# A change to a kernel

A Trainium2 kernel in raw Bass. Each change is traced through the code before it is run; then its result is given, and at the end why.

## The inputs

From the reference program:

~~~python
D_MODEL = 1024
BATCH = 1
SEQ = 1024
DEPTH = 1
CHUNK = 64
PLE_DIM = 256
EPS = 1e-6
A_HEADS = 4
A_DK = 128
A_DV = 128
A_WIDTH = A_HEADS * A_DV
B_HEADS = 8
B_HD = 64
B_WIDTH = B_HEADS * B_HD
B_LEFT_CHUNKS = 8
B_BAND = (B_LEFT_CHUNKS + 1) * CHUNK
MAX_REL = 128
N_REL = 2 * MAX_REL + 1
D_FF = ((8 * D_MODEL // 3 + 255) // 256) * 256
IN_SIZES = (A_HEADS * A_DK, A_HEADS * A_DK, A_WIDTH, A_WIDTH,
            B_WIDTH, B_WIDTH, B_WIDTH,
            D_MODEL, D_MODEL)
D_IN = sum(IN_SIZES)
DEPTH_2 = 2
N_A = max(1, DEPTH_2 // 2)
N_B = DEPTH_2 - N_A
D_RNN = 1280
RNN_BLOCKS = 10
RNN_BW = D_RNN // RNN_BLOCKS
CONV_WIDTH = 4
LRU_C = 8.0
N_HEADS = 8
QK_NOPE = 128
QK_ROPE = 64
V_DIM = 128
KV_RANK = 256
Q_RANK = 384
ROPE_THETA = 10000.0
Q_BLOCK = 128
ATTN_SCALE = (QK_NOPE + QK_ROPE) ** -0.5
_drawn_inputs = setup_inputs
def setup_inputs(seed=0):
    out = dict(first_inputs(seed))
    for name, value in second_inputs(seed + 1).items():
        if name != "x":
            out[name + "_2"] = value
    return out
def setup_inputs(seed=0):
    import zlib
    import numpy as np
    out = dict(_drawn_inputs(seed))
    spreads = {}
    factors = {'norm_mix_g': 6.799,
     'hgrn_onorm_g': 8.0,
     'attn_qnorm_g': 8.0,
     'attn_knorm_g': 8.0,
     'attn_rel_bias': 6.69,
     'norm_ffn_g': 6.873,
     'norm_ple_g': 8.0,
     'norm_a_2': 6.205,
     'b_rg_2': 8.0,
     'b_ig_2': 8.0,
     'norm_kv_2': 8.0,
     'kv_norm_2': 8.0,
     'norm_b_2': 8.0,
     'q_norm_2': 8.0,
     'final_norm_2': 2.838}
    for name, (base, spread) in spreads.items():
        noise = np.random.default_rng([zlib.crc32(name.encode()), seed]).standard_normal(out[name].shape)
        drawn = base * np.exp(spread * noise) if base else spread * noise
        out[name] = __import__('jax').numpy.asarray(drawn.astype(out[name].dtype))
    for name, factor in factors.items():
        out[name] = (out[name] * factor).astype(out[name].dtype)
    return out
~~~

## The kernel

This version passes the check below. Parts that the changes do not touch are left out, as marked.

~~~python
import numpy as np
from contextlib import ExitStack
import concourse.bass as bass
from concourse import mybir
F32 = mybir.dt.float32
F32R = mybir.dt.float32r
ACT = mybir.ActivationFunctionType
ALU = mybir.AluOpType
AX = mybir.AxisListType
P = 128
D = 1024
S = 1024
HALF = 512
EPS = 1e-6
DC = D // P
# ... lines 16 to 23 left out
SCALE_C = float((128 + 64) ** -0.5)
NEG = -1e30
LEVELS = (64, 32, 16, 8, 4, 2, 1)
NT = S // P
# ... lines 28 to 41 left out
STAGE = {}
# ... lines 43 to 53 left out
K_UNIT = STAGE["uqr0"][0]
# ... lines 55 to 109 left out
def half_of(h):
    return slice(h * HALF, (h + 1) * HALF)
# ... lines 112 to 127 left out
def await_at_least(eng, semaphore, count):
    if not isinstance(count, int) or count > 0:
        eng.wait_ge(semaphore, count)
def fused_kernel(nc, a):
    ctx = ExitStack()
    with ctx:
        def sem(name):
            return ctx.enter_context(nc.semaphore(name))
        BASE = (nc.sbuf_base + 31) // 32 * 32
        REG = 32768
        def at(name, shape, off, dt=F32):
            return nc.alloc_sbuf_tensor_at(name, shape, dt, offset=BASE + off)
        def R(r, kib=0):
            return r * REG + kib * 1024
# ... lines 142 to 164 left out
        ps = ctx.enter_context(nc.psum_tensor("ps", [P, 8, HALF], F32))
# ... lines 166 to 201 left out
        blocks = {p: [at(f"h_ffn_{name}_{part}", [P, 4, HALF], R(r, k + 8 * i), F32R) for i, part in enumerate(("high", "low"))]
                  for p, name, r, k in ((1, "first_early", 0, 0), (2, "second_early", 0, 16), (5, "first_change", 1, 0), (3, "second_late", 1, 16),
                                        (6, "corner", 3, 0), (7, "late_change", 3, 16), (4, "corner_less_early", 4, 0))}
        raw_blocks = {p: at(f"h_ffn_{name}_raw", [P, 4, HALF], R(r, k + 8)) for p, name, r, k in
                      ((5, "first_change", 1, 0), (6, "corner", 3, 8), (7, "late_change", 3, 16), (4, "corner_less_early", 4, 0))}
        late_staged = at("w_staged_late", [P, 2, 1024], R(4, 16))
        slot_late = [at(f"w_{n}_late", [P, HALF], R(4, k), F32R) for n, k in (("high", 24), ("low", 26))]
        sums = at("weight_sums", [P, 2, HALF], R(4, 28))
        first_sums, corner_terms_sb = at("weight_sums_first", [P, 2, HALF], MISC + 16384), at("corner_terms", [P, 2, HALF], R(4, 28))
        gate_sq, first_copy, up_late = sq[:, 0], sq[:, 1, 0:HALF], sq[:, 1, HALF:S]
# ... lines 212 to 223 left out
        conv = at("rnn_conv", [P, S], MISC + 4096)
        convH, convL = at("rnn_conv_high", [P, S], MISC + 8192, F32R), at("rnn_conv_low", [P, S], R(4, 16), F32R)
        r_buf = at("rnn_r", [P, S], MISC + 12288)
        i_buf = at("rnn_i", [P, S], MISC + 16384)
        w_ri = at("rnn_gate_weights", [P, RB, 2 * P], R(4, 20))
        w_riH, w_riL = [at(f"rnn_gate_weights_{n}", [P, 2 * P], R(4, k), F32R) for n, k in (("high", 30), ("low", 31))]
# ... lines 230 to 236 left out
        k_rope = at("k_rope", [P, S], R(1, 24))
        rotate = at("rope_rotate", [P, P], R(1, 28))
        causal = at("causal_mask", [P, P], R(1, 28) + 512)
        causal_r = at("causal_mask_r", [P, P], R(1, 30), F32R)
        cos_sin = at("cos_sin", [P, 2, S], R(4, 24))
        latent_squares = at("latent_squares", [P, S], R(4, 28))
        cgate = full("mla_gate", 0)
        k_nopeH, k_nopeL = full("k_nope_high", 2, F32R, 0, 2), full("k_nope_low", 2, F32R, 8, 2)
        q_nopeH, q_nopeL = full("q_nope_high", 2, F32R, 16, 2), full("q_nope_low", 2, F32R, 24, 2)
        q_ropeS = full("q_rope_split", 3, F32R, 0, 2)
        v_mla = [at(f"v_mla{k}", [P, NT, 2 * P], R(*place)) for k, place in enumerate(((3, 8), (4, 16)))]
# ... lines 248 to 253 stand in the diff
        x5 = full("x_last", 3)
        out_sb = full("x_out", 4)
        s_load = [sem(f"unit_loaded{j}") for j in range(2)]
        s_value_load = sem("value_columns_loaded")
        s_split = sem("unit_split")
        s_mm = sem("tile_done")
        s_free = [sem(f"bank{b}_read") for b in range(4)]
# ... lines 261 to 272 left out
        s_bsq, s_bsum, s_bln, s_brstd, s_bn = [sem(f"head_norm_{n}") for n in ("square", "sum", "ln", "rstd", "done")]
# ... lines 274 to 295 left out
        s_c2, s_cs, s_crstd, s_cw, s_cwh, s_cwl = [sem(f"latent_{n}") for n in ("square", "sum", "rstd", "chain", "high", "low")]
        s_rot, s_kr, s_cg = sem("k_rotated"), sem("k_rope_chain"), sem("mla_gate_silu")
        s_rotq, s_rqe, s_qready = [sem(f"q_rope_{n}") for n in ("rotated", "chain", "ready")]
        s_pread, s_normed = sem("mla_projection_read"), sem("mla_probs_normed")
        s_krH, s_krL, s_qrH, s_qrL = [sem(f"{n}_rope_{part}") for n in "kq" for part in ("high", "low")]
        s_qnH = sem("nope_high")
        s_y7h, s_y7l = sem("mla_y_high"), sem("mla_y_low")
        class Continued:
            def __init__(self, semaphore, start):
                self.semaphore, self.start = semaphore, start
            def at(self, count):
                return self.semaphore, self.start + count
        weight_sum, weight_low = Continued(s_lD, 28), Continued(s_kb, 4)
        weight_high, copied = Continued(s_lE, 28), Continued(s_hOe, 16)
        product_done, result_read, result_scaled = Continued(s_hO, 16), Continued(s_lP, 36), Continued(s_lQ, 28)
# ... lines 311 to 316 stand in the diff
        block = ctx.enter_context(nc.Block())
        def base(stage):
            u0, t0, n, T, C = STAGE[stage]
            return u0, t0, n * T, MM_PER_UNIT // (2 * T)
        def mm_count(stage, item, h):
# ... lines 322 to 357 left out
        def _(sp):
# ... lines 359 to 399 left out
            def load_pair(n):
                if n == 1:
                    sp.wait_ge(s_mm, MM_PER_UNIT * FF_UNIT)
# ... lines 403 to 409 left out
            def store_act(m):
                sp.wait_ge(s_act, 2 * m + 2)
                sp.dma_start(act_scratch(m), tmp[:]).then_inc(act_stored.semaphore, 16)
# ... lines 413 to 435 left out
            for u in range(u0 + 2, u0 + 24):
                load_unit(u)
                if u == u0 + 9:
                    sp.wait_ge(s_mm, MM_PER_UNIT * (u0 + 8))
# ... lines 440 to 451 left out
        def _(pool):
            def split(i, j, loads_elsewhere=0):
                u = 2 * i + j
                pool.wait_ge(s_load[j], (i + (1 - loads_elsewhere)) * 16)
                if not (isinstance(i, int) and i == 0):
                    pool.wait_ge(s_mm, (u - 1) * MM_PER_UNIT)
# ... lines 458 to 503 left out
            def weight_summed(out, first, second, operation, done):
                if done:
                    pool.wait_ge(*weight_sum.at(done))
                nc.gpsimd.tensor_tensor(out, first, second, operation).then_inc(weight_sum.semaphore, 1)
            def weight_lowered(n, p):
                k = product_index(n, p)
                pool.wait_ge(*weight_high.at(k + 1))
                H, L = weight_slot(k)
                nc.gpsimd.tensor_tensor(L, weight_source(n, p), f32(H), ALU.subtract).then_inc(weight_low.semaphore, 1)
# ... lines 513 to 529 left out
            pool.wait_ge(s_mm, MM_PER_UNIT * (FF_UNIT - 1))
# ... lines 531 to 535 left out
            pool.wait_ge(s_mm, MM_PER_UNIT * FF_UNIT)
# ... lines 537 to 569 left out
            for u in range(K_UNIT, K_UNIT + 12):
                if (u - K_UNIT) % 3 == 2:
                    pool.wait_ge(s_value_load, 16 * ((u - K_UNIT) // 3 + 1))
                if u > K_UNIT and (u - K_UNIT) % 3 == 0:
                    pool.wait_ge(s_mm, MM_PER_UNIT * (u - 3) + MLA_COUNT[13])
                split_late(u // 2, u % 2)
            pool.wait_ge(s_mm, MM_PER_UNIT * (K_UNIT + 9) + MLA_COUNT[13])
            items_of(pool, LOADS, split_late, K_UNIT + 12)
        class Attention:
            def __init__(self, name, items, width, scale, probs, probsT):
                self.items, self.width, self.scale, self.probs, self.probsT = items, width, scale, probs, probsT
                (self.scored, self.negated, self.probed, self.transposed, self.copied, self.summed,
                 self.inverted, self.outL) = [
# ... lines 583 to 595 left out
            return near + far + ([j - 4] if nk == 5 else [])
        band = Attention("band", [(c, j, min(j + 1, 5)) for j in reversed(range(NT)) for c in range(4)], HD_B, 1.0, probs_b, probsT_b)
        s_sums, s_invT, s_inverse = sem("band_block_inverted"), sem("band_inverse_transposed"), sem("band_inverse_copied")
        mla = Attention("mla", [(h, j, j + 1) for h in range(8) for j in reversed(range(NT))], P, SCALE_C, probs_c, probsT_c)
        def mla_scores_of(n):
# ... lines 601 to 607 stand in the diff
        def _(pe):
            def tile(stage, i, j, slot, width, column, chunks, rhs, first_wait=None, between=None, low_chunk=None):
                u0, t0, _, inc = base(stage)
                def bank_read(h):
                    await_at_least(pe, s_free[bank_of(stage, j, h)], use_of(stage, i, j))
                def chunk(h, n, c, r, low_r=None):
                    low_r = r if low_r is None else low_r
                    bank, tok = bank_of(stage, j, h), half_of(h)
# ... lines 616 to 618 left out
                    nc.tensor.matmul(ps[:, bank], wH, rhs[0][:, r, tok], start=(n == 0), stop=False)
                    nc.tensor.matmul(ps[:, bank], wH, rhs[1][:, low_r, tok], start=False, stop=False)
                    last = nc.tensor.matmul(ps[:, bank], wL, rhs[0][:, r, tok], start=False, stop=last_chunk)
                    if last_chunk:
                        last.then_inc(s_mm, inc)
# ... lines 624 to 659 left out
            def projected(stage, t, h, first=0, last=DC):
                bank, tok, slot = projection_bank(stage, t, h), half_of(h), (STAGE[stage][0] + t) % 2
                if first == 0:
                    if h == 0:
                        pe.wait_ge(s_split, STAGE[stage][0] + t + 1)
                    if bank < 4:
                        await_at_least(pe, s_free[bank], use_of(stage, 0, t))
# ... lines 667 to 675 left out
                if last == DC:
                    done.then_inc(s_mm, 8)
# ... lines 678 to 694 left out
            for g in range(2):
# ... lines 696 to 718 left out
                for m in range(LEVEL_STEPS):
                    pe.wait_ge(s_lQ, LEVEL_STEPS * g + m + 1)
                    bank, size = level_bank(m), LEVELS[m // 2]
# ... lines 722 to 801 left out
            pe.wait_ge(s_bn, DC)
            def band_scores(p):
# ... lines 804 to 816 left out
                last.then_inc(band.scored, 1)
# ... lines 818 to 826 left out
            def band_values(p):
                c, j, nk = band.items[p]
                pe.wait_ge(band.copied, 2 * p + 2)
                await_at_least(pe, band.outL, p // 4)
# ... lines 831 to 872 left out
            def product(n, p):
                k = product_index(n, p)
                bank = product_bank(n, p)
# ... lines 876 to 892 left out
                if p == 4:
                    before_last.then_inc(s_mm, 2 * MM_PER_UNIT)
                last.then_inc(product_done.semaphore, 1)
# ... lines 896 to 921 left out
            def rnn_gates(n):
# ... lines 923 to 925 left out
                for g in range(2):
                    wH, wL = [w[:, g * P:(g + 1) * P] for w in (w_riH, w_riL)]
                    for h in range(2):
                        bank, tok = 4 + 2 * g + h, half_of(h)
                        nc.tensor.matmul(ps[:, bank], wH, convH[:, tok], start=True, stop=False)
                        nc.tensor.matmul(ps[:, bank], wH, convL[:, tok], start=False, stop=False)
                        nc.tensor.matmul(ps[:, bank], wL, convH[:, tok], start=False, stop=True).then_inc(s_ri, 1)
# ... lines 933 to 952 left out
            def latent(k):
                def hook():
                    pe.wait_ge(*latent_added.at(1 + 2 * k))
                    await_at_least(pe, s_crstd, 2 * k)
# ... lines 957 to 960 left out
            gemm("cgate", (h6H, h6L), None, latent(1))
            pe.wait_ge(s_cconst, 48)
            pe.wait_ge(s_ldone, 4)
            for h in range(2):
                nc.tensor.matmul(ps[:, 6 + h], rotate[:], tmp[:, half_of(h)], start=True, stop=True).then_inc(s_rot, 1)
            def mla_matmuls(m, i_tile, pitch, chunks, column, high_low, h):
                bank, slot = mla_bank(m), i_tile % 2
                H, L = high_low
                for c in range(chunks):
                    wH = w_high[:, slot, c * pitch + column:c * pitch + column + P]
                    wL = w_low[:, slot, c * pitch + column:c * pitch + column + P]
                    nc.tensor.matmul(ps[:, bank], wH, H[:, c, half_of(h)], start=(c == 0), stop=False)
                    nc.tensor.matmul(ps[:, bank], wH, L[:, c, half_of(h)], start=False, stop=False)
                    last = nc.tensor.matmul(ps[:, bank], wL, H[:, c, half_of(h)], start=False, stop=(c == chunks - 1))
                return last
            def mla_projection(m):
                p, i = m // 16, m % 16
                u0, bank = K_UNIT + 3 * p, mla_bank(m)
# ... lines 979 to 986 stand in the diff
                    pe.wait_ge(s_split, u0 + 1)
                    mla_matmuls(m, u0, P, 3, 0, (cqH, cqL), i).then_inc(s_mm, 8)
                elif i in (2, 4, 12, 13):
                    t, h = (0, i // 2 - 1) if i < 12 else (1, i - 12)
                    pe.wait_ge(s_split, u0 + 2)
                    mla_matmuls(m, u0 + 1, 2 * P, 3, t * P, (cqH, cqL), h).then_inc(s_mm, 4)
# ... lines 993 to 999 stand in the diff
                    mla_matmuls(m, u0 + 2, HALF, 2, t * P, (ckvH, ckvL), h).then_inc(s_mm, 2)
                else:
                    slot = (u0 + 2) % 2
                    for k in range(2):
                        tok = slice((2 * (i - 8) + k) * P, (2 * (i - 8) + k + 1) * P)
                        out = ps[:, bank, k * 2 * P:(k + 1) * 2 * P]
# ... lines 1006 to 1011 left out
                    last.then_inc(s_mm, 2)
            def mla_scores(n):
                H, j, nk = mla.items[n]
                e = H % 2
                if n % 8 < 2:
                    pe.wait_ge(s_pread, 12 if H == 0 else 16 * (H // 2) + (16 if e else 8))
                    pe.wait_ge(s_qrL, H + 1)
                    pe.wait_ge(s_krL, 1)
                await_at_least(pe, mla.probed, n - 1)
                queries = slice(j * P, (j + 1) * P)
                for b in range((nk + 3) // 4):
                    k0, k1 = b * HALF, min((b + 1) * HALF, nk * P)
                    bank = 2 * (n % 2) + b
                    out = ps[:, bank, 0:k1 - k0]
# ... lines 1026 to 1031 left out
                    if diagonal:
                        last = nc.tensor.matmul(ps[:, bank, k1 - k0 - P:k1 - k0], ident_r[:], causal_r[:], start=False, stop=True)
                last.then_inc(mla.scored, 1)
            def mla_transposed(n):
                nk = mla.items[n][2]
                pe.wait_ge(s_normed, n + 1)
                await_at_least(pe, mla.copied, n)
                for k in range(nk):
                    last = nc.tensor.transpose(transposed_flat[:, k * P:(k + 1) * P], mla.probs[:, n % 2, k * P:(k + 1) * P], ident[:])
                last.then_inc(mla.transposed, 1)
            def mla_values(n):
                H, _, nk = mla.items[n]
                if n % 16 == 0:
                    pe.wait_ge(s_pread, 16 * (n // 16) + 12)
                pe.wait_ge(mla.copied, n + 1)
                await_at_least(pe, mla.outL, n)
                for k in range(nk):
                    last = nc.tensor.matmul(ps[:, 6, 0:P], v_mla[H // 2 % 2][:, k, (H % 2) * P:(H % 2 + 1) * P],
                                            mla.probsT[:, n % 2, k * P:(k + 1) * P], start=(k == 0), stop=(k == nk - 1))
                last.then_inc(mla.summed, 1)
# ... lines 1052 to 1054 left out
            pe.wait_ge(s_kr, 2)
            mla_scores(0)
            mla_scores(1)
            for n in range(64):
                fillers = mla_fillers(n)
                mla_transposed(n)
                if len(fillers) == 2:
                    mla_projection(fillers[0])
                if n + 2 < 64:
                    mla_scores(n + 2)
# ... lines 1065 to 1071 stand in the diff
            gemm("wob", (y7H, y7L), lambda r: (s_y7l, r + 1), between_last=lambda: last_sum(0))
            last_sum(1)
        @block.scalar
        def _(act):
            def split_x(q, x, H, gain, ready=None, squares=True, late=0, n=DC):
                def chunk(i, j):
# ... lines 1078 to 1083 left out
                    if H is not None:
                        last = nc.scalar.activation(chunk_of(H, m), chunk_of(x, m), ACT.Copy, scale=vec[:, bass.ds(m + gain, 1)])
# ... lines 1086 to 1106 left out
            for m in range(DC):
                act.wait_ge((s_x if m % 2 else s_xe)[m // 2], 16)
                nc.scalar.activation(h1H[:, m], x1[:, m], ACT.Copy, scale=V(G_MIX + m)).then_inc(s_h, 1)
# ... lines 1110 to 1118 left out
            nc.scalar.activation(ident_r[:], ident[:], ACT.Copy).then_inc(s_ldone, 1)
# ... lines 1120 to 1162 left out
            for g in range(2):
# ... lines 1164 to 1166 left out
                for b in range(4):
                    act.wait_ge(s_iT, 4 * g + b + 1)
                    nc.scalar.activation(zi[:, b * 2 * CG:(b + 1) * 2 * CG], ps[:, 4 + b], ACT.Copy).then_inc(s_iTe, 1)
# ... lines 1170 to 1180 left out
                for b in range(4):
                    act.wait_ge(s_hT, 4 * g + b + 1)
                    nc.scalar.activation(k_end[:, b * 2 * CG:(b + 1) * 2 * CG], ps[:, 4 + b], ACT.Copy).then_inc(s_hTe, 1)
                if g == 0:
                    gate_silu(1)
                for c in range(NT):
                    part = slice(c * CG, (c + 1) * CG)
                    act.wait_ge(s_hO, NT * g + c + 1)
                    nc.scalar.activation(o_h[:, part], ps[:, 5, 0:CG], ACT.Copy, scale=float(P ** -0.5)).then_inc(s_hOe, 1)
# ... lines 1190 to 1195 left out
            def head_squares(c):
# ... lines 1197 to 1200 left out
                nc.scalar.activation(squares_high[:], tmp[:], ACT.Copy).then_inc(s_bsq, 1)
            def head_rstd(c):
                act.wait_ge(s_bsum, 2 * c + 2)
                await_at_least(act, s_bn, c)
                for h in range(2):
                    nc.scalar.activation(acc[:, half_of(h)], ps[:, 4 + h], ACT.Ln, bias=eps, scale=1.0 / HD_B).then_inc(s_bln, 1)
                for h in range(2):
                    act.wait_ge(s_bln, 2 * c + h + 1)
# ... lines 1209 to 1211 left out
            for c in range(DC):
                head_squares(c)
                head_rstd(c)
                if c < 4:
                    for t in (2 * c, 2 * c + 1):
                        act.wait_ge(s_vT, t + 1)
                        nc.scalar.activation(v_tok[:, t], ps[:, 6 + t % 2], ACT.Copy).then_inc(s_vt, 1)
            for h in range(2):
                act.wait_ge(s_gst[h], 16 * GATE_FIRST["gates1"])
            def inverse_copied(blocks_done):
                act.wait_ge(s_invT, blocks_done)
                await_at_least(act, band.outL, blocks_done - 1)
                nc.scalar.activation(inverse_sums[:].rearrange("p c t -> p (c t)"), ps[:, 4], ACT.Copy).then_inc(s_inverse, 1)
# ... lines 1225 to 1234 left out
            for m in range(4):
                nc.scalar.activation(oaH[:, m], oa[m // GH][:, m % GH], ACT.Copy).then_inc(s_oh, 1)
# ... lines 1237 to 1243 left out
            act.wait_ge(band.outL, NT)
            for m in range(4):
                nc.scalar.activation(obH[:, m], ob[:, m], ACT.Copy).then_inc(s_oh, 1)
# ... lines 1247 to 1249 left out
            act.wait_ge(s_mm, MM_PER_UNIT * STAGE["merge"][0])
# ... lines 1251 to 1256 left out
            def merged_high(i, j):
                m = 2 * i + j
                act.wait_ge(s_mg, m + 1)
                nc.scalar.activation(chunk_of(mgH, m), gate_in[:, j, 0], ACT.Copy).then_inc(s_mgh, 1)
# ... lines 1261 to 1269 left out
            def weight_heightened(n, p):
                k = product_index(n, p)
                if k < 4:
                    act.wait_ge(s_mm, MM_PER_UNIT * (FF_UNIT - 1 + k // 2))
                elif k == 4:
                    act.wait_ge(s_mm, MM_PER_UNIT * FF_UNIT)
# ... lines 1276 to 1281 left out
                nc.scalar.activation(weight_slot(k)[0], weight_source(n, p), ACT.Copy).then_inc(weight_high.semaphore, 1)
            def block_heightened(p, c, scale=1.0):
                H = blocks[p][0]
                act.wait_ge(*block_raw.at({5: c + 1, 6: 4 + 2 * c + 2, 7: 12 + 2 * c + 2, 4: 12 + 2 * c + 1}[p]))
                nc.scalar.activation(H[:, c], raw_blocks[p][:, c], ACT.Copy, scale=scale).then_inc(block_high.semaphore, 1)
            def first_copied(n):
                act.wait_ge(*(result_read.at(5 * n) if n else (s_l, 2 * DC)))
                act.wait_ge(*product_done.at(product_index(n, 1) + 1))
                nc.scalar.activation(first_copy, ps[:, product_bank(n, 1)], ACT.Copy).then_inc(copied.semaphore, 1)
            def up_copied(n):
# ... lines 1292 to 1294 left out
                nc.scalar.activation(up_late, ps[:, product_bank(n, 5)], ACT.Copy).then_inc(copied.semaphore, 1)
# ... lines 1296 to 1298 left out
            def corner_term_of(c, times):
# ... lines 1300 to 1302 left out
                nc.scalar.activation(corner_terms_sb[:, c % 2], x2[:, 4 + c, half_of(1)], ACT.Copy, scale=gain(4 + c)).then_inc(corner_term.semaphore, 1)
            for m in range(DC):
# ... lines 1305 to 1312 left out
                else:
                    nc.scalar.activation(blocks[3][0][:, m % 4], x2[:, m, half_of(1)], ACT.Copy, scale=gain(m)).then_inc(s_h, 1)
# ... lines 1315 to 1322 left out
            nc.scalar.activation(sq[:, 1], x2[:, DC - 1], ACT.Square).then_inc(corner_term.semaphore, 1)
# ... lines 1324 to 1377 left out
            def act_high(m):
                g, r = ff_group(m)
                act.wait_ge(*act_loaded(m))
                nc.scalar.activation(act_groups[g][0][:, r], act_raw[g][:, r], ACT.Copy).then_inc(s_acth, 1)
# ... lines 1382 to 1387 left out
            act.wait_ge(s_mm, mm_count("dn1", 7, 1))
            act.dma_start(p_in[:], a["pT"]).then_inc(s_x2, 16)
            act.wait_ge(s_x2, 32)
            for c in range(2):
                nc.scalar.activation(pH[:, c], p_in[:, c], ACT.Copy).then_inc(s_ph, 1)
            split_x(2, x2, h2H, G_PLE, updated("dn2"))
            norm_rstd(2)
            def ple(i, j):
# ... lines 1396 to 1401 left out
                nc.scalar.activation(chunk_of(h4H, m), chunk_of(x2, m), ACT.Copy, scale=vec[:, bass.ds(m + G_A, 1)]).then_inc(s_h, 1)
# ... lines 1403 to 1408 left out
            def y_high(n):
                act.wait_ge(s_yg, n + 1)
                nc.scalar.activation(chunk_of(yH, n), chunk_of(rgate, n), ACT.Copy).then_inc(s_yh, 1)
# ... lines 1412 to 1423 left out
            def x_reloaded():
                act.wait_ge(s_mm, mm_count("xg", 2 * RB - 1, 1))
                for k in range(4):
                    act.dma_start(x4[:, 2 * k:2 * k + 2], a["x_spill_rnn"][:, 2 * k:2 * k + 2]).then_inc(s_x[k], 16)
            def rnn_block(n):
# ... lines 1429 to 1431 left out
                nc.scalar.activation(w_riH[:], w_ri[:, n] if static else w_ri[:, bass.ds(n, 1)], ACT.Copy).then_inc(s_wrh, 1)
                act.wait_ge(s_cv, 4 * n + 4)
                nc.scalar.activation(convH[:], conv[:], ACT.Copy).then_inc(s_ch, 1)
# ... lines 1435 to 1450 left out
            for k, (stage, chunks, width, src, H) in enumerate((("dkv", 2, 256, ckv, ckvH), ("cq", 3, 384, cq, cqH))):
                if k == 0:
                    act.wait_ge(s_free[bank_of(stage, 2, 1)], use_of(stage, 0, 2) + 1)
                    act.dma_start(rotate[:], a["rotate"]).then_inc(s_cconst, 16)
# ... lines 1455 to 1464 left out
                inverse_root([(acc[:, half_of(h)], ps[:, 4 + h], 1.0 / width, s_crstd) for h in range(2)])
                for c in range(chunks):
                    act.wait_ge(s_cw, 2 * k + c + 1)
                    nc.scalar.activation(H[:, c], src[:, c], ACT.Copy).then_inc(s_cwh, 1)
# ... lines 1469 to 1474 stand in the diff
                nc.scalar.activation(chunk_of(cgate, 2 * i + j), chunk_of(cgate, 2 * i + j), ACT.Silu).then_inc(s_cg, 1)
            items_of(act, DC, mla_gate)
            act.wait_ge(s_kr, 4)
            nc.scalar.activation(k_ropeH[:, 0], k_rope[:], ACT.Copy).then_inc(s_krH, 1)
# ... lines 1479 to 1484 stand in the diff
                    h, dst = (i - 6 if i < 12 else i - 14), k_nopeH
                else:
                    return
                act.wait_ge(s_mm, mla_done(m))
                await_at_least(act, mla.scored, 8 * (2 * p + t - 1))
                nc.scalar.activation(dst[:, t, half_of(h)], ps[:, mla_bank(m)], ACT.Copy).then_inc(s_qnH, 1)
            def mla_rope_high(H):
                rows = slice(64 * (H % 2), 64 * (H % 2) + 64)
                act.wait_ge(s_qready, 2 * (H // 2) + 2)
                await_at_least(act, mla.scored, 8 * (H - 1))
                nc.scalar.activation(q_ropeS[rows, H % 2], q_rope[rows], ACT.Copy).then_inc(s_qrH, 1)
            def mla_exp(n):
                q, nk = n % 4, mla.items[n][2]
                act.wait_ge(mla.negated, n + 1)
                await_at_least(act, mla.transposed, n - 1)
                nc.scalar.activation(mla.probs[:, n % 2, 0:nk * P], mla_scores_of(n), ACT.Exp,
                                     bias=stat[:, 4 + q:5 + q], accum_out=stat[:, 8 + q:9 + q]).then_inc(mla.probed, 1)
            def mla_normed(n):
                q, nk = n % 4, mla.items[n][2]
                act.wait_ge(mla.inverted, n + 1)
                nc.scalar.activation(mla.probs[:, n % 2, 0:nk * P], mla.probs[:, n % 2, 0:nk * P], ACT.Copy,
# ... lines 1506 to 1513 left out
            for n in range(64):
# ... lines 1515 to 1521 left out
                    mla_high(fillers[0])
                if n + 2 < 64:
                    mla_exp(n + 2)
                if fillers:
# ... lines 1526 to 1535 stand in the diff
                act.wait_ge(s_free[bank_of("wob", 1, h)], use_of("wob", 3, 1) + 1)
                nc.scalar.activation(sq[:, 1, half_of(h)], x5[:, DC - 1, half_of(h)], ACT.Square).then_inc(s_fsq, 1)
                nc.scalar.activation(derived[0:1, 73:74], eps[0:1], ACT.Ln)
                act.wait_ge(s_nsum, 2 * 5 + h + 1)
                inverse_root([(rstd[:, half_of(h)], ps[:, 4 + h], 1.0 / D, s_rstd)])
        @block.vector
        def _(dve):
            def low_of(L, source, H):
                return nc.vector.tensor_tensor(L, source, f32(H), ALU.subtract)
# ... lines 1545 to 1563 left out
            def read(stage, i, j, h, operation):
                dve.wait_ge(s_mm, mm_count(stage, 2 * i + j, h))
                bank = bank_of(stage, j, h)
                operation(ps[:, bank]).then_inc(s_free[bank], 1)
# ... lines 1568 to 1589 left out
            def projection_read(stage, t, h, operation):
                dve.wait_ge(s_mm, mm_count(stage, t, h))
# ... lines 1592 to 1754 left out
            def head_normed(c):
                dve.wait_ge(s_brstd, 2 * c + 2)
                nc.vector.scalar_tensor_tensor(out=qk_b[:, c], in0=qk_b[:, c], scalar=qk_gains[:, c:c + 1],
                                               in1=acc[:], op0=ALU.mult, op1=ALU.mult).then_inc(s_bn, 1)
# ... lines 1759 to 1766 left out
            def squares_low_of(c):
                dve.wait_ge(s_bsq, 2 * c + 2)
                low_of(squares_low[:], tmp[:], squares_high[:]).then_inc(squares_lowered.semaphore, 1)
# ... lines 1770 to 1862 left out
            def block_lowered(p, c, scale=1.0):
                H, L = blocks[p]
# ... lines 1865 to 1908 left out
            def result(n, p, out, other):
                dve.wait_ge(*product_done.at(product_index(n, p) + 1))
                nc.vector.tensor_tensor(out, ps[:, product_bank(n, p)], other, ALU.add).then_inc(result_read.semaphore, 1)
                dve.wait_ge(*result_read.at(5 * n + {2: 1, 3: 2, 6: 3, 7: 4, 4: 5}[p]))
            def summed(out, first, second):
                nc.vector.tensor_tensor(out, first, second, ALU.add).then_inc(result_sum.semaphore, 1)
            def rescaled(x, h):
                return nc.vector.tensor_tensor(x, x, rstd[:, half_of(h)], ALU.mult)
            def ff_pair(n):
# ... lines 1918 to 1922 left out
                rescaled(gate_early, 0).then_inc(result_scaled.semaphore, 1)
# ... lines 1924 to 1928 left out
                rescaled(gate_late, 1).then_inc(result_scaled.semaphore, 1)
# ... lines 1930 to 1932 left out
                rescaled(up_late, 1).then_inc(result_scaled.semaphore, 1)
# ... lines 1934 to 1938 left out
            def ff_pair_early(n):
                gate_early = gate_sq[:, half_of(0)]
                result(n, 4, up_early, first_copy)
                rescaled(up_early, 0).then_inc(result_sum.semaphore, 1)
                dve.wait_ge(*result_sum.at(3 * n + 3))
                nc.vector.tensor_tensor(tmp[:, half_of(0)], gate_early, up_early, ALU.mult).then_inc(s_act, 1)
            def act_low(m):
                g, r = ff_group(m)
                H, L = act_groups[g]
                dve.wait_ge(s_acth, m + 1)
                low_of(L[:, r], act_raw[g][:, r], H[:, r]).then_inc(s_actl, 1)
            def first_pair():
# ... lines 1951 to 1963 left out
                rescaled(gate_early, 0).then_inc(result_scaled.semaphore, 1)
                dve.wait_ge(*result_sum.at(2))
                rescaled(gate_late, 1).then_inc(result_scaled.semaphore, 1)
                rescaled(up_late, 1).then_inc(result_scaled.semaphore, 1)
                rescaled(up_early, 0).then_inc(result_sum.semaphore, 1)
# ... lines 1969 to 1974 left out
            def last_pair(n):
# ... lines 1976 to 1979 left out
                rescaled(gate_early, 0).then_inc(result_scaled.semaphore, 1)
# ... lines 1981 to 1987 left out
                rescaled(gate_late, 1).then_inc(result_scaled.semaphore, 1)
# ... lines 1989 to 1996 left out
                rescaled(up_late, 1).then_inc(result_scaled.semaphore, 1)
                rescaled(up_early, 0).then_inc(result_sum.semaphore, 1)
# ... lines 1999 to 2014 left out
            for c in range(2):
                dve.wait_ge(s_ph, c + 1)
                low_of(pL[:, c], p_in[:, c], pH[:, c]).then_inc(s_pl, 1)
            split_x(2, x2, h2H, h2L, G_PLE, add_to("dn2", x2))
            for t in range(DC):
                if t == 6:
                    dve.wait_ge(s_mm, mm_count("proj", 7, 1))
# ... lines 2022 to 2053 left out
            def y_low(n):
                dve.wait_ge(s_yh, n + 1)
                low_of(chunk_of(yL, n), chunk_of(rgate, n), chunk_of(yH, n)).then_inc(s_yl, 1)
# ... lines 2057 to 2059 left out
            def rnn_block(n):
# ... lines 2061 to 2075 left out
                low_of(w_riL[:], w_ri[:, n] if first else w_ri[:, bass.ds(n, 1)], w_riH[:]).then_inc(s_wrl, 1)
                dve.wait_ge(s_ch, n + 1)
                low_of(convL[:], conv[:], convH[:]).then_inc(s_cl, 1)
# ... lines 2079 to 2127 left out
            for k, (stage, chunks, src, H, L, gains) in enumerate((("dkv", 2, ckv, ckvH, ckvL, V(V_KVN, 2)), ("cq", 3, cq, cqH, cqL, latent_gains))):
# ... lines 2129 to 2134 left out
                for c in range(1, chunks):
# ... lines 2136 to 2138 left out
                    nc.vector.tensor_tensor(acc[:], acc[:], latent_squares[:], ALU.add).then_inc(latent_added.semaphore, 1)
                dve.wait_ge(s_crstd, 2 * k + 2)
# ... lines 2141 to 2143 left out
                for c in range(chunks):
                    dve.wait_ge(s_cwh, 2 * k + c + 1)
                    low_of(L[:, c], src[:, c], H[:, c]).then_inc(s_cwl, 1)
            dve.wait_ge(s_xs5, 16)
            scaled("cgate", cgate)
            for h in range(2):
                dve.wait_ge(s_rot, h + 1)
                nc.vector.tensor_tensor(sq[:, 0, half_of(h)], ps[:, 6 + h], cos_sin[:, 1, half_of(h)], ALU.mult).then_inc(s_kr, 1)
            nc.vector.tensor_tensor(k_rope[:], tmp[:], cos_sin[:, 0], ALU.mult).then_inc(s_kr, 1)
            dve.wait_ge(s_kr, 3)
            nc.vector.tensor_tensor(k_rope[:], k_rope[:], sq[:, 0], ALU.add).then_inc(s_kr, 1)
            dve.wait_ge(s_krH, 1)
            low_of(k_ropeL[:, 0], k_rope[:], k_ropeH[:, 0]).then_inc(s_krL, 1)
            def mla_read(m):
                p, i = m // 16, m % 16
# ... lines 2159 to 2165 stand in the diff
                    dve.wait_ge(s_rotq, 2 * p + h + 1)
                    nc.vector.tensor_tensor(turned, bank, cos_sin[:, 1, half_of(h)], ALU.mult).then_inc(s_pread, 1)
                    nc.vector.tensor_tensor(x, x, cos_sin[:, 0, half_of(h)], ALU.mult).then_inc(s_rqe, 1)
                    dve.wait_ge(s_rqe, 2 * p + h + 1)
                    dve.wait_ge(s_pread, m + 1)
                    nc.vector.tensor_tensor(x, x, turned, ALU.add).then_inc(s_qready, 1)
                elif i in (2, 4, 12, 13, 6, 7, 14, 15):
                    h = {2: 0, 4: 1, 12: 0, 13: 1, 6: 0, 7: 1, 14: 0, 15: 1}[i]
                    H, L = (q_nopeH, q_nopeL) if i in (2, 4, 12, 13) else (k_nopeH, k_nopeL)
                    dve.wait_ge(s_qnH, 8 * p + {2: 1, 4: 2, 6: 3, 7: 4, 12: 5, 13: 6, 14: 7, 15: 8}[i])
                    low_of(L[:, t, half_of(h)], bank, H[:, t, half_of(h)]).then_inc(s_pread, 1)
                else:
                    r = 2 * (i - 8)
                    dve.wait_ge(s_mm, mla_done(m))
                    await_at_least(dve, mla.summed, 16 * (p - 1))
                    nc.vector.tensor_copy(v_mla[p % 2][:, r:r + 2].rearrange("p r n -> p (r n)"), bank).then_inc(s_pread, 1)
            def mla_rope_low(H):
# ... lines 2183 to 2185 left out
                low_of(q_ropeS[other, e], q_rope[rows], q_ropeS[rows, e]).then_inc(s_qrL, 1)
            def mla_max(n):
                q = n % 4
                dve.wait_ge(mla.scored, n + 1)
                nc.vector.reduce_max(stat[:, 4 + q:5 + q], mla_scores_of(n), AX.X, negate=True).then_inc(mla.negated, 1)
            def mla_inverse(n):
                q = n % 4
                dve.wait_ge(mla.probed, n + 1)
                nc.vector.reciprocal(stat[:, 12 + q:13 + q], stat[:, 8 + q:9 + q]).then_inc(mla.inverted, 1)
            def mla_probs_copied(m):
                nk = mla.items[m][2]
# ... lines 2197 to 2202 stand in the diff
                y = cgate[:, H, j * P:(j + 1) * P]
                nc.vector.tensor_tensor(y, ps[:, 6, 0:P], y, ALU.mult).then_inc(mla.outL, 1)
            for m in range(12):
                if m == 6:
                    mla_rope_low(0)
# ... lines 2208 to 2212 left out
            for n in range(64):
# ... lines 2214 to 2219 left out
                mla_probs_copied(n)
                if len(fillers) == 2:
                    mla_read(fillers[0])
                if n + 2 < 64:
# ... lines 2224 to 2235 stand in the diff
            for h in range(2):
                xm = x5[:, DC - 1, half_of(h)]
                read("wob", 3, 1, h, lambda p: nc.vector.tensor_tensor(xm, p, xm, ALU.add))
                dve.wait_ge(s_fsq, h + 1)
# ... lines 2240 to 2291 left out
def _constants():
# ... lines 2293 to 2295 left out
    rotate = np.zeros((P, P), np.float32)
# ... lines 2297 to 2341 left out
~~~

## The check

Each version is built for the chip and then run in the instruction-level simulator with its race detector on. The run must end, and the outputs must be finite and agree with the reference within bounds. A version can fail by a data race, a semaphore race, a deadlock, NaN or inf, wrong values, a read of memory that it has not written, or a refusal by the build. The simulator fills memory that was never written with NaN and refuses most reads of bytes that still belong to an earlier tile.

## Change 1, to the kernel above

~~~diff
--- before.py
+++ after.py
@@ -248,6 +248,8 @@
         rotated = at("q_rope_rotated", [P, S], R(3, 28))
         k_ropeH, k_ropeL = full("k_rope_high", 3, F32R, 16, 1), full("k_rope_low", 3, F32R, 20, 1)
         q_rope = at("q_rope", [P, S], R(3, 24))
+        rope_high, rope_low = at("q_rope_high", [P, S], R(1, 24), F32R), at("q_rope_low", [P, S], R(3, 28), F32R)
+        rotate_r = at("rope_rotate_r", [P, P], R(1, 29), F32R)
         probs_c = at("probs_mla", [P, 2, S], MISC + 4096)
         probsT_c = at("probs_mla_T", [P, 2, S], MISC + 12288)
         y7H, y7L = full("y_mla_high", 2, F32R), full("y_mla_low", 1, F32R)
@@ -311,6 +313,7 @@
         result_sum = Continued(s_hw, 8)
         act_stored, pair_loaded = Continued(s_hm, 16), [s_load, s_gin]
         block_raw, block_high, block_low, corner_term = Continued(s_hst, 14), Continued(s_h2, 16), Continued(s_hout, 8), Continued(s_iTe, 8)
+        rope_highed, rope_copied = Continued(s_bln, 16), Continued(s_bn, 8)
         squares_lowered, latent_added = Continued(s_ha, 12), Continued(s_hscan, 2)
         s_out, s_fin = sem("out_stored"), sem("out_ready")
         s_fsq, s_fsum = sem("last_squares"), sem("last_square_sum")
@@ -601,7 +604,7 @@
             b = 2 * (n % 2)
             return ps[:, b:b + 2].rearrange("p b n -> p (b n)")[:, 0:mla.items[n][2] * P]
         def mla_bank(m):
-            return m % 4 if m < 12 else 7
+            return m % 8 if m < 12 else 7
         def mla_done(m):
             return MM_PER_UNIT * (K_UNIT + 3 * (m // 16)) + MLA_COUNT[m % 16]
         @block.tensor
@@ -979,8 +982,12 @@
                 if m < 4:
                     t = 6 + m // 2
                     pe.wait_ge(s_free[m], use_of("cgate", 0, 6 + (bank_of("cgate", 0, 0) // 2 + m // 2) % 2) + 1)
+                elif m < 6:
+                    pe.wait_ge(s_crstd, 4)
+                elif m < 8:
+                    pe.wait_ge(s_kr, 2)
                 elif m < 12:
-                    pe.wait_ge(s_pread, m - 3)
+                    pe.wait_ge(s_pread, m - 7)
                 else:
                     pe.wait_ge(s_pread, m)
                 if i in (0, 1):
@@ -993,7 +1000,8 @@
                 elif i in (3, 5):
                     h = i // 2 - 1
                     pe.wait_ge(s_pread, 16 * p + h + 1)
-                    nc.tensor.matmul(ps[:, bank], rotate[:], q_rope[:, half_of(h)], start=True, stop=True).then_inc(s_rotq, 1)
+                    nc.tensor.matmul(ps[:, bank], rotate_r[:], rope_high[:, half_of(h)], start=True, stop=False)
+                    nc.tensor.matmul(ps[:, bank], rotate_r[:], rope_low[:, half_of(h)], start=False, stop=True).then_inc(s_rotq, 1)
                 elif i in (6, 7, 14, 15):
                     t, h = (0, i - 6) if i < 12 else (1, i - 14)
                     pe.wait_ge(s_split, u0 + 3)
@@ -1065,7 +1073,6 @@
                 if fillers:
                     mla_projection(fillers[-1])
                 mla_values(n)
-            pe.wait_ge(mla.outL, 64)
             def last_sum(h):
                 pe.wait_ge(s_fsum, h + 1)
                 nc.tensor.matmul(ps[:, 4 + h], ones[:], acc[:, half_of(h)], start=True, stop=True).then_inc(s_nsum, 1)
@@ -1469,6 +1476,7 @@
             act.wait_ge(s_cwl, 5)
             act.wait_ge(s_cconst, 32)
             act.dma_start(cos_sin[:], a["cos_sin"]).then_inc(s_cconst, 16)
+            nc.scalar.activation(rotate_r[:], rotate[:], ACT.Copy)
             nc.scalar.activation(causal_r[:], causal[:], ACT.Copy).then_inc(s_ldone, 1)
             def mla_gate(i, j):
                 act.wait_ge(s_free[bank_of("cgate", j, 1)], use_of("cgate", i, j) + 1)
@@ -1479,6 +1487,12 @@
             def mla_high(m):
                 p, i = m // 16, m % 16
                 t = i // 12
+                if i in (0, 1):
+                    act.wait_ge(s_mm, mla_done(m))
+                    act.wait_ge(s_krL, 1)
+                    await_at_least(act, s_rotq, 2 * p)
+                    nc.scalar.activation(rope_high[:, half_of(i)], ps[:, mla_bank(m)], ACT.Copy).then_inc(rope_highed.semaphore, 1)
+                    return
                 if i in (2, 4, 12, 13):
                     h, dst = (i // 2 - 1 if i < 12 else i - 12), q_nopeH
                 elif i in (6, 7, 14, 15):
@@ -1526,10 +1540,13 @@
                     mla_high(fillers[-1])
                 if n + 2 < 64:
                     mla_normed(n + 2)
+            act.wait_ge(mla.scored, 64)
+            act.wait_ge(mla.outL, 56)
+            for m in range(DC - 1):
+                nc.scalar.activation(y7H[:, m], cgate[:, m], ACT.Copy).then_inc(s_y7h, 1)
             act.wait_ge(mla.outL, 64)
             act.dma_start(x5[:], a["x_spill_mla"]).then_inc(s_xld5, 16)
-            for m in range(DC):
-                nc.scalar.activation(y7H[:, m], cgate[:, m], ACT.Copy).then_inc(s_y7h, 1)
+            nc.scalar.activation(y7H[:, DC - 1], cgate[:, DC - 1], ACT.Copy).then_inc(s_y7h, 1)
             split_x(6, x5, None, 0, updated("wob"), late=4, n=DC - 1)
             act.wait_ge(s_l, 52 + 6)
             for h in range(2):
@@ -2159,7 +2176,11 @@
                 t, bank = i // 12, ps[:, mla_bank(m)]
                 if i in (0, 1):
                     dve.wait_ge(s_mm, mla_done(m))
-                    nc.vector.tensor_copy(q_rope[:, half_of(i)], bank).then_inc(s_pread, 1)
+                    nc.vector.tensor_copy(q_rope[:, half_of(i)], bank).then_inc(rope_copied.semaphore, 1)
+                    dve.wait_ge(*rope_copied.at(2 * p + i + 1))
+                    dve.wait_ge(*rope_highed.at(2 * p + i + 1))
+                    await_at_least(dve, s_qready, 2 * p)
+                    low_of(rope_low[:, half_of(i)], q_rope[:, half_of(i)], rope_high[:, half_of(i)]).then_inc(s_pread, 1)
                 elif i in (3, 5):
                     h = i // 2 - 1
                     x, turned = q_rope[:, half_of(h)], rotated[:, half_of(h)]
@@ -2197,6 +2218,9 @@
                 dve.wait_ge(mla.transposed, m + 1)
                 await_at_least(dve, mla.summed, m - 1)
                 nc.vector.tensor_copy(mla.probsT[:, m % 2, 0:nk * P], transposed_flat[:, 0:nk * P]).then_inc(mla.copied, 1)
+            def y_low_of(m):
+                dve.wait_ge(s_y7h, m + 1)
+                low_of(y7L[:, m], cgate[:, m], y7H[:, m]).then_inc(s_y7l, 1)
             def mla_gated(m):
                 H, j, _ = mla.items[m]
                 dve.wait_ge(mla.summed, m + 1)
@@ -2224,12 +2248,14 @@
                     mla_max(n + 2)
                 if fillers:
                     mla_read(fillers[-1])
+                if n == 63:
+                    y_low_of(0)
+                    y_low_of(1)
                 mla_gated(n)
                 if n + 2 < 64:
                     mla_inverse(n + 2)
-            for m in range(DC):
-                dve.wait_ge(s_y7h, m + 1)
-                low_of(y7L[:, m], cgate[:, m], y7H[:, m]).then_inc(s_y7l, 1)
+            for m in range(2, DC):
+                y_low_of(m)
             dve.wait_ge(s_xld5, 16)
             split_x(6, x5, None, None, 0, add_to("wob", x5), late=4, n=DC - 1)
             dve.wait_ge(s_l, 52 + 7)
~~~

### Trace

1. The diff, hunk by hunk.
   - Tensors: `rope_high` at R(1,24) (4 KiB, the bytes of `k_rope`), `rope_low` at R(3,28) (the bytes of `rotated`), `rotate_r` at R(1,29) (512 bytes).
   - Counters: `rope_highed` on `s_bln` from 16, `rope_copied` on `s_bn` from 8.
   - `mla_bank` becomes `m % 8` for m < 12, with new PE waits on `s_crstd`, `s_kr` and `s_pread, m - 7`.
   - PE rotates with two F32R matmuls instead of one F32 matmul.
   - PE loses `pe.wait_ge(mla.outL, 64)`.
   - ACT writes `rotate_r`; `mla_high` gains i = 0, 1.
   - ACT tail: chunks 0 to 6 of `y7H` are copied after `outL` 56, chunk 7 after 64.
   - DVE: `mla_read` for i = 0, 1 gains `low_of`; `y_low_of(0)` and `(1)` move before `mla_gated(63)`.

2. Space in R1. `rotate` takes 28 KiB to 28.5, `causal` 28.5 to 29, `rotate_r` 29 to 29.5, `causal_r` starts at 30. No printed tensor of this phase other than the later `y7L` covers 29 to 29.5. Earlier occupants stand partly in left-out lines. In R3, `v_mla[0]` is 8 to 16, `k_ropeH` 16 to 20, `k_ropeL` 20 to 24, `q_rope` 24 to 28. The only printed overlaps are the deliberate ones.

3. `rotate_r`: is its source loaded, and is its write ordered before PE? ACT passes `act.wait_ge(s_cconst, 32)` first, the same wait that guards `causal`; the `cos_sin` increment is issued only after it. The write has no increment. Its first reader is m = 3, behind `s_pread` >= 1. That increment follows `rope_highed` 17, produced by a later ACT instruction. The Trainium skill's PSUM page states that the ScalarE queue is strict FIFO, so the later ACT completion carries the earlier write. Closed.

4. Counters. `s_bln` gets two increments for each of 8 head chunks, 16 in all; `s_bn` gets one per chunk, 8 in all. Those match the starts 16 and 8. For p = 0, i = 0 the waits are `s_bn` >= 9 and `s_bln` >= 17; for p = 3, i = 1 they are 16 and 24. Each counter has one producing engine, so no other printed increment can meet the wait.

5. `rope_high` overwrites `k_rope`. Readers of `k_rope` are ACT (`k_ropeH`) and DVE (`low_of(k_ropeL...)`, which increments `s_krL`). ACT waits `s_krL` >= 1, so both reads are over. For p = 1, ACT waits `s_rotq` >= 2: both p = 0 rotations have completed, and these waited for `s_pread` 1 and 2, so the DVE reads of `rope_high` are finished too. For p = 3 the wait is 6. Closed.

6. `rope_low` shares bytes with `rotated`. In p = 0, DVE writes both halves of `rope_low`; PE reads half 0 for `s_rotq` 1; DVE waits `s_rotq` >= 2p + h + 1 before writing `turned`, so half 0 is consumed first. Half 1 follows the same line with 2. In p = 1, `await_at_least(dve, s_qready, 2)` holds until both adds that read `turned` are done. Does `low_of` read a stale `q_rope`? It waits `rope_copied`, the required same-engine wait. Closed.

7. Operands. `rotate_r`, `rope_high` and `rope_low` are all F32R, produced by ACT or DVE, and 512 columns fill one bank. The pair is start=True/stop=False, then start=False/stop=True, with nothing between in that bank. `rotate` is a rotation matrix and high plus low carries the value, as other products here do.

8. Banks for m = 0 to 11: 0..7, then 0..3.
   - m = 4, 5 use banks 4, 5. Their last readers are the latent roots; `s_crstd` gains 2 per latent (`dve.wait_ge(s_crstd, 2 * k + 2)`), so 4 means both done.
   - m = 6, 7 use banks 6, 7, read by DVE for the k rotation; the first two `s_kr` increments are those reads, and PE waits 2.
   - m = 8 waits `s_pread` >= 1, the read of m = 0 in bank 0; m = 11 waits 4, the read of m = 3.
   - m = 12 waits `s_pread` >= 12, covering m = 7 in bank 7.
   - `mla_scores(0)` waits `s_pread` 12 before banks 0 and 1, and transposes and values come behind the scores.
   
   Each m gives exactly one `s_pread`, since the i = 0, 1 increment moved to `low_of`.

9. Two readers of one bank. For i = 0, 1, ACT (`nc.scalar.activation(rope_high...)`) and DVE (`nc.vector.tensor_copy(q_rope...)`) both start on `s_mm` alone. DVE's wait on `rope_highed` comes after its copy. Nothing orders the two reads of bank 0, 1 or later 7. The Trainium skill's PSUM page states that two engines on one bank and quadrant at once collide on the chip, reads against reads included. That is a real hardware hazard. In the simulator's terms both are reads of settled data: neither changes bytes, and the next PE write waits for `s_pread`, which follows both. Whether the detector counts two reads as a bank conflict is not shown, so this remains the open risk.

10. Can the new waits deadlock? `mla_high(0)` needs `s_mm` for m = 0 and `s_krL`; DVE gives `s_krL` before any `mla_read`. In the main loop ACT runs `mla_high(fillers[0])`, `mla_exp(n + 2)`, `mla_high(fillers[-1])`; DVE runs `mla_read(fillers[0])`, `mla_max(n + 2)`, `mla_read(fillers[-1])`. A trailing i = 0 waits in DVE for ACT, which waits for `negated` n + 3, already given by that `mla_max`. PE has issued the projection before `mla_values(n)`. No cycle.

11. Tail on ACT. `mla.scored` 64 ends every read of the nope tensors under `y7H` in R2. Items run head by head, 8 each, so `outL` 56 means heads 0 to 6 are gated, which are chunks 0 to 6 of `cgate`. Chunk 7 and the `x5` load stay behind 64, when the last values have read R3.

12. Tail on DVE. At n = 63, `y_low_of(0)` and `(1)` wait `s_y7h` 1 and 2. ACT needs only `scored` 64 and `outL` 56, both reachable before gate 63. They write R1 from 0 to 8 KiB, behind `scored` 64, so all projections and scores that preceded on PE have completed. Chunks 6 and 7 of `y7L` cover `rope_high`, the constants and `causal_r`; all their PE readers precede `scored` 64. Closed.

13. The removed PE wait. What did it cover? The wob product starts on `s_y7l` >= 1, so its input is ready. Score banks 0 to 3 were read by the `mla_exp` calls up to `mla_exp(63)`, all before `s_normed` 64, which `mla_transposed(63)` waited for. Bank 6 is still read by `mla_gated(63)`, but wob tiles use the `s_free` banks 0 to 3 and `last_sum` uses 4 + h, whose transposes were read before `copied` 64. Rows r are gated by `(s_y7l, r + 1)`. Closed.

14. Weighing. Every reused byte and bank has a printed wait, and the counts agree. The riskiest new access is the pair of unordered reads in step 9; the reuse behind them is closed by `low_of(rope_low...).then_inc(s_pread, 1)` after both waits. Since neither read can alter the other's bytes, the forecast is a pass, with a bank conflict as the main way to be wrong.

Verdict before the run: it passes the check (chance of passing: 66 in 100).

### Result

The version failed with a data race.

~~~text
PsumBankConflict: PSUM bank conflict (core 0): Activation READ(ps) and the earlier DVE READ(ps) both use PSUM bank 0, partitions 0-31, and nothing orders them: the earlier instruction is DVE instruction #1428 and engine Activation is only synchronized with DVE instructions through #1427.
Prior Instruction I-18610 : DVE TensorCopy wait:S[tile_done]>=3016 out=[dt.float32@q_rope_193_set:[[1024, 128], [1, 512]]] in=[dt.float32@ps_set:[[4096, 128], [1, 512]]]  update:S[head_norm_done]++1
Current Instruction I-15058 : ACT Activation wait:S[k_rope_low]>=1 out=[dt.float32r@q_rope_high_194_set:[[1024, 128], [1, 512]]] in=[dt.float32@ps_set:[[4096, 128], [1, 512]], 0, 1, 0] func=ActivationFunctionType.Copy  update:S[head_norm_ln]++1
~~~

## Trying a fix

Step 9 already found this fault. Its two unordered reads are the message's pair: DVE `TensorCopy` into `q_rope`, waiting only for `tile_done` 3016, and Activation into `q_rope_high`, both on bank 0. The repair moves DVE's existing `rope_highed` wait ahead of the copy, covering every p and i.

~~~diff
--- before.py
+++ after.py
@@ -2177,7 +2177,7 @@
                 if i in (0, 1):
                     dve.wait_ge(s_mm, mla_done(m))
+                    dve.wait_ge(*rope_highed.at(2 * p + i + 1))
                     nc.vector.tensor_copy(q_rope[:, half_of(i)], bank).then_inc(rope_copied.semaphore, 1)
                     dve.wait_ge(*rope_copied.at(2 * p + i + 1))
-                    dve.wait_ge(*rope_highed.at(2 * p + i + 1))
                     await_at_least(dve, s_qready, 2 * p)
                     low_of(rope_low[:, half_of(i)], q_rope[:, half_of(i)], rope_high[:, half_of(i)]).then_inc(s_pread, 1)
~~~

`rope_highed` rises when ACT has finished its read, so DVE's copy of the same bank now follows it, as the nope reads already follow `s_qnH`. No count or byte changes. ACT never waits for `rope_copied`, so no new cycle arises. What remains is a fault that the early stop hid: the unsignalled `rotate_r` write, the earlier occupants of its bytes in left-out lines, or the shortened tail. The printed waits favour a pass. Chance of passing: 80 in 100.

The patched version passed the check.

The run confirms that `rope_highed` before the copy removes the conflict and that no printed wait forms a cycle; the patched version was not run on a chip. The patch cures the fault. It gives up the overlap of the two bank reads, and DVE's copy now also follows, through ACT, `s_krL` and `s_rotq`. The `rotate_r` bytes and the shortened tail were not tested alone; their earlier users stand partly in left-out lines.

## Why change 1 failed

The deciding rule stands in the check's message and in the Trainium skill's PSUM page: accesses of one bank and quadrant by ScalarE and VectorE must be ordered, reads against reads included. In the kernel before the change the printed `mla_high` had no case for i in (0, 1), so DVE alone read that bank for these items.

A chip would meet this fault where the reads overlap: the PSUM page measured ScalarE-read with VectorE-read as raising `PSUM_COLLISION`, with mostly wrong data.

The trace in hindsight. Step 9 found the pair and cited the rule, then discounted it because the reads leave "settled data" unchanged; step 14 forecast a pass on that ground. Yet the page that step 9 cites says that colliding readers mostly get wrong data, so unchanged bytes in the bank do not make the reads safe. Step 9's "on `s_mm` alone" holds for DVE only: ACT also waits for `s_krL` and `s_rotq`, but neither follows DVE's copy of the same item.

Step 11 names the wrong region: the last values, of head 7, read `v_mla[1]` in R4. Its conclusion holds, since `outL` 64 comes after all values, those that read `v_mla[0]` in R3 included. Step 14's "Every reused byte and bank has a printed wait" claims more than step 2, which leaves earlier occupants to left-out lines.

The printed neighbour showed the needed pattern: for i in (2, 4, 12, 13, 6, 7, 14, 15) DVE waits `s_qnH` before its `low_of` reads the bank that ACT has read. The branch for i in (0, 1) had no such wait before its copy.

Step 4's totals 16 and 8 and its waits 9/17 and 16/24 recount correctly. Step 13's "wob tiles use the `s_free` banks 0 to 3" rests on lines partly left out. The patched version keeps the change's other edits and passed, so the check found no further fault in them.

To carry over. When a change adds a second engine's access to a PSUM bank and quadrant, look for a wait that puts one engine's access after the other's; a shared wait on the producing matmul does not order the two, and two reads still conflict.
